# A change to a kernel

A Trainium2 kernel in Tile. Each change is traced through the code before it is run; then its result is given, and at the end why.

## The inputs

From the reference program:

~~~python
D_MODEL = 1024
BATCH = 1
SEQ = 256
DEPTH = 2
GRID_W = 64
CTX_LEN = 256
HEAD_DIM = 64
ATTN_WIDTH = D_MODEL // 2
N_Q_HEADS = ATTN_WIDTH // HEAD_DIM
N_KV_HEADS = N_Q_HEADS // 4
GQA_GROUP = N_Q_HEADS // N_KV_HEADS
KV_WIDTH = N_KV_HEADS * HEAD_DIM
POOL_WINDOWS = (2, 4, 8, 16)
N_POOL_GROUPS = len(POOL_WINDOWS)
POOL_WIDTH = D_MODEL // 4
POOL_GROUP = POOL_WIDTH // N_POOL_GROUPS
N_FOURIER_GROUPS = 4
FOURIER_WIDTH = D_MODEL // 4
FOURIER_GROUP = FOURIER_WIDTH // N_FOURIER_GROUPS
MIX_WIDTH = ATTN_WIDTH + POOL_WIDTH + FOURIER_WIDTH
Q_END = ATTN_WIDTH
K_END = Q_END + KV_WIDTH
KV_END = K_END + KV_WIDTH
POOL_END = KV_END + POOL_WIDTH
IN_WIDTH = POOL_END + FOURIER_WIDTH
D_FF = -(-8 * D_MODEL // (3 * 256)) * 256
Q_BLOCK = 128
ROPE_THETA = 10000.0
EPS = 1e-6
DEPTH_2 = 1
D_MIX = D_MODEL
D_ATT = D_MIX // 2
ATT_HEAD_DIM = 64
ATT_HEADS = D_ATT // ATT_HEAD_DIM
D_MLSTM = D_MIX - D_ATT
MLSTM_HEADS = 4
MLSTM_HEAD_DIM = D_MLSTM // MLSTM_HEADS
def setup_inputs(seed=0):
    out = dict(first_inputs(seed))
    for name, value in second_inputs(seed + 1).items():
        if name != "x":
            out[name + "_2"] = value
    return out
def setup_inputs(seed=0):
    import zlib
    import numpy as np
    out = dict(_drawn_inputs(seed))
    spreads = {}
    factors = {'b_ada': 2.732,
     'g_mix': 4.772,
     'g_ffn': 2.847,
     'q_gain': 8.0,
     'k_gain': 8.0,
     'pool_scale': 6.508,
     'b_ada_2': 3.596,
     'norm1_g_2': 8.0,
     'conv_b_2': 64.0,
     'attn_out_g_2': 8.0,
     'mlstm_out_g_2': 8.0,
     'norm2_g_2': 8.0,
     'b_rg_2': 8.0,
     'b_re_2': 34.337,
     'norm_f_g_2': 8.755}
    for name, (base, spread) in spreads.items():
        noise = np.random.default_rng([zlib.crc32(name.encode()), seed]).standard_normal(out[name].shape)
        drawn = base * np.exp(spread * noise) if base else spread * noise
        out[name] = jnp.asarray(drawn.astype(out[name].dtype))
    for name, factor in factors.items():
        out[name] = (out[name] * factor).astype(out[name].dtype)
    return out
~~~

## The kernel

This version passes the check below. Parts that the changes do not touch are left out, as marked.

~~~python
from contextlib import ExitStack
import concourse.bass as bass
import concourse.tile as tile
from concourse import mybir
from concourse.bass import ds
from concourse._compat import with_exitstack
F32 = mybir.dt.float32
F32R = mybir.dt.float32r
I32 = mybir.dt.int32
AF = mybir.ActivationFunctionType
OP = mybir.AluOpType
AX = mybir.AxisListType
PSUM = bass.MemoryType.PSUM
D = 1024
KD = 8
FF = 22
FBLK = ((0, 8), (8, 7), (15, 7))
EPS = 1e-6
DEPTH = 2
CAP = 32
TWO_PI = (6.28125, 0.0019350051879882812, 3.019916050561733e-07)
INV_2PI = 0.15915494309189535
HALF_PI = 1.5707963267948966
PI_IN = 3.1415925
MAGIC = 12582912.0
COLS = {}
_n = 0
for _name, _w in (
    [(f"b_ada{l}", 48) for l in range(DEPTH)]
    + [(f"g_mix{l}", 8) for l in range(DEPTH)]
    + [(f"g_ffn{l}", 8) for l in range(DEPTH)]
    + [(f"q_gain{l}", 1) for l in range(DEPTH)]
    + [(f"k_gain{l}", 1) for l in range(DEPTH)]
    + [(f"pool_scale{l}", 2) for l in range(DEPTH)]
    + [("b_ada2", 48), ("norm1_g", 8), ("norm2_g", 8), ("norm_f_g", 8), ("conv_w", 32), ("conv_b", 8),
       ("attn_g", 4), ("mlstm_g", 4), ("b_gate", 1), ("invf", 1), ("sign", 1)]
):
    COLS[_name] = (_n, _w)
    _n += _w
NCOLS = _n
@with_exitstack
def network(ctx: ExitStack, tc: tile.TileContext, a, out, dbg=None):
    nc = tc.nc
    PE, ACT, DVE, POOL = nc.tensor, nc.scalar, nc.vector, nc.gpsimd
    cst = ctx.enter_context(tc.tile_pool(name="cst", bufs=1))
    rawp = ctx.enter_context(tc.tile_pool(name="rawp", bufs=6))
    psum = ctx.enter_context(tc.tile_pool(name="psum", bufs=1, space=PSUM))
    def load(name, shape, dtype=F32):
        t = cst.tile(shape, dtype, name=name + "_sb", tag=name)
        nc.sync.dma_start(t, a[name])
        return t
    silu_c = load("cvec", [128, 2, KD, 32])
    cols = load("cols", [128, NCOLS])
    ident = load("ident", [128, 128])
    headsel = load("headsel", [128, 2])
    res = cst.tile([128, KD, 256], F32, name="res")
    def r_(k, s):
        return (res if s == 0 else resc)[:, k]
    onescol = cst.tile([128, 1], F32, name="onescol")
    POOL.memset(onescol, 1.0)
    acc2 = cst.tile([128, 256], F32, name="acc2")
    mhalf = cst.tile([128, 16], F32, name="mhalf")
    POOL.memset(mhalf, -0.5)
    def col(name, i=0, n=None):
        o, w = COLS[name]
        return cols[:, o + i:o + i + (n or 1)]
    def colv(name):
        o, w = COLS[name]
        return cols[:, o:o + w]
    raws, turn = [rawp] * 6, [0]
    def more_raw(name, n):
        p = ctx.enter_context(tc.tile_pool(name=name, bufs=n))
        t = turn[0] % len(raws)
        raws[:] = raws[t:] + raws[:t] + [p] * n
        turn[0] = 0
    def raw_load(src, n):
        pool = raws[turn[0] % len(raws)]
        turn[0] += 1
        t = pool.tile([128, 2048], F32, name="raw", tag="raw")
        nc.sync.dma_start(t[:, :n], src)
        return t
    def psmm():
        return psum.tile([128, 512], F32, name="mm", tag="mm", bufs=3)
    def pstp():
        return psum.tile([128, 512], F32, name="tp", tag="tp", bufs=2)
    ACT.activation(silu_c, silu_c, AF.Silu)
    mod = [cst.tile([128, 48, 2], F32, name=f"mod{i}") for i in range(3)]
    def ada(i, j, pool):
        ps = psum.tile([128, 512], F32, name="ada", tag="ada")
        cv = silu_c[:, 0 if i < 2 else 1]
        for u in range(2):
            w = raw_load(a["w_ada"][i, j, u], 2048)
            for g in range(4):
                PE.matmul(ps[32 * g:32 * g + 32, :], cv[:, 4 * u + g, :], w[:, 512 * g:512 * g + 512],
                          start=u == 0, stop=u == 1)
        r = pool.tile([128, 512], F32, name="adar", tag="adar", bufs=1)
        ACT.activation(r, ps, AF.Copy)
        pt = pstp()
        for q in range(4):
            PE.transpose(pt[:, 128 * q:128 * q + 128], r[:, 128 * q:128 * q + 128], ident)
        v = mod[i][:, 4 * j:4 * j + 4, :]
        DVE.reduce_sum(out=v, in_=pt.rearrange("p (q g c) -> p q c g", q=4, g=4)[:, :, 0:2, :], axis=AX.X)
        b = col(f"b_ada{i}", 4 * j, 4)
        DVE.tensor_tensor(out=v, in0=v, in1=b[:, :, None].to_broadcast([128, 4, 2]), op=OP.add)
    def ada_dve(i, j, pool):
        nv = 2 if i < 2 else 1
        accs = [pool.tile([128, 512], F32, name=f"dv{c}", tag=f"dv{c}", bufs=1) for c in range(nv)]
        for u in range(2):
            w = raw_load(a["w_ada"][i, j, u], 2048)
            for g in range(4):
                for c, ac in enumerate(accs):
                    sc, ws = silu_c[:, 0 if i < 2 else 1, 4 * u + g, c:c + 1], w[:, 512 * g:512 * g + 512]
                    if u + g == 0:
                        DVE.tensor_scalar(ac, ws, sc, None, op0=OP.mult)
                    else:
                        DVE.scalar_tensor_tensor(ac, ws, sc, ac, op0=OP.mult, op1=OP.add)
        for c, ac in enumerate(accs):
            pt = pstp()
            for q in range(4):
                PE.transpose(pt[:, 128 * q:128 * q + 128], ac[:, 128 * q:128 * q + 128], ident)
            v = mod[i][:, 4 * j:4 * j + 4, c]
            DVE.reduce_sum(out=v, in_=pt.rearrange("p (q t) -> p q t", q=4), axis=AX.X)
            DVE.tensor_tensor(out=v, in0=v, in1=col(f"b_ada{i}", 4 * j, 4), op=OP.add)
    def scale_half(t, i, sec, gname, h):
        s = slice(4 * h, 4 * h + 4)
        DVE.scalar_tensor_tensor(t[:, s], mod[i][:, 8 * sec + 4 * h:8 * sec + 4 * h + 4, :], 1.0,
                                 colv(gname)[:, s, None].to_broadcast([128, 4, 2]), op0=OP.add, op1=OP.mult)
    def scale_cols(i, sec, gname):
        t = cst.tile([128, KD, 2], F32, name=f"A{i}_{sec}")
        for h in range(2):
            scale_half(t, i, sec, gname, h)
        return t
    def split(p, raw, n):
        wh = p.wp.tile([128, 1024], F32R, name="wh", tag="wh")
        wl = p.wp.tile([128, 1024], F32R, name="wl", tag="wl")
        ACT.activation(wh[:, :n], raw, AF.Copy)
        p.count += 1
        eng = POOL if p.share and p.count % p.share == 0 else DVE
        eng.tensor_tensor(out=wl[:, :n], in0=raw, in1=wh[:, :n], op=OP.subtract)
        return wh, wl
    def linear(p, raw, kc, hh, hl, n, first=0):
        wh, wl = split(p, raw, kc * 128)
        ps = psmm()
        for kk in range(kc):
            k = (kk + first) % kc
            s = slice(128 * k, 128 * k + 128)
            for i, (w, h) in enumerate(((wh, hh), (wh, hl), (wl, hh))):
                PE.matmul(ps[:, :n], w[:, s], h[k][:, :n],
                          start=kk == 0 and i == 0, stop=kk == kc - 1 and i == 2)
        return ps
    def rstd_bc(p, acc, n):
        nt = n // 128
        pt = pstp()
        for c in range(nt):
            PE.matmul(pt[:, c:c + 1], acc[:, 128 * c:128 * c + 128], onescol, start=True, stop=True)
        ms = p.wk.tile([128, 4], F32, name="ms")
        DVE.tensor_scalar(ms[:, :nt], pt[:, :nt], 1.0 / D, EPS, op0=OP.mult, op1=OP.add)
        rs = p.wk.tile([128, 4], F32, name="rs")
        POOL.tensor_tensor(out=rs[:, :nt], in0=ms[:, :nt], in1=mhalf[:, :nt], op=OP.pow)
        bc = pstp()
        for c in range(nt):
            PE.transpose(bc[:, 128 * c:128 * c + 128], rs[:, c:c + 1].to_broadcast([128, 128]), ident)
        return bc
    def sq_acc(p, acc, k, parts):
        c = slice(256 * parts[0], 256 * parts[-1] + 256)
        sq = acc if k == 0 else p.wk.tile([128, p.n], F32, name="sq", tag="sq", bufs=2)
        for s in parts:
            ACT.activation(sq[:, 256 * s:256 * s + 256], r_(k, s), AF.Square)
        if k:
            DVE.tensor_tensor(out=acc[:, c], in0=acc[:, c], in1=sq[:, c], op=OP.add)
    def new_acc(p):
        return p.wk.tile([128, p.n], F32, name="acc", tag="acc", bufs=1)
    def htiles(p):
        return (p.hp.tile([128, p.n], F32R, name="hh", tag="hh"), p.hp.tile([128, p.n], F32R, name="hl", tag="hl"))
    def modulated(p, acc, n, A, i, sec, mid=None):
        bc = rstd_bc(p, acc, n)
        hh, hl = [], []
        for k in range(KD):
            if k == 4 and mid:
                mid()
            t = p.wk.tile([128, p.n], F32, name="t", tag="t")
            h1, h2 = htiles(p)
            for s in range(n // 256):
                c = slice(256 * s, 256 * s + 256)
                sh = mod[i][:, 8 * sec + k, s:s + 1]
                DVE.scalar_tensor_tensor(t[:, c], r_(k, s), A[:, k, s:s + 1], bc[:, c], op0=OP.mult, op1=OP.mult)
                ACT.activation(h1[:, c], t[:, c], AF.Identity, bias=sh)
                DVE.scalar_tensor_tensor(h2[:, c], t[:, c], sh, h1[:, c], op0=OP.add, op1=OP.subtract)
            hh.append(h1)
            hl.append(h2)
        return hh, hl
    def split_act(p, src, n, scale=None, dst=None):
        h1, h2 = dst or htiles(p)
        if scale is None:
            ACT.activation(h1[:, :n], src, AF.Copy)
            DVE.tensor_tensor(out=h2[:, :n], in0=src, in1=h1[:, :n], op=OP.subtract)
        else:
            ACT.activation(h1[:, :n], src, AF.Copy, scale=scale)
            DVE.scalar_tensor_tensor(h2[:, :n], src, scale, h1[:, :n], op0=OP.mult, op1=OP.subtract)
        return h1, h2
    todo = [(i, j) for i in range(3) for j in (0, 2, 1, *range(3, 12))]
    def fill(p, n, last=99, how=ada):
        for _ in range(n):
            if todo and todo[0] < (last, 0):
                how(*todo.pop(0), p.wk)
    class Pools:
        share = count = 0
    with ExitStack() as b1:
        hp = b1.enter_context(tc.tile_pool(name="hp", bufs=8))
        ap_ = b1.enter_context(tc.tile_pool(name="actp", bufs=20))
        wp = b1.enter_context(tc.tile_pool(name="wp", bufs=3))
        wk = b1.enter_context(tc.tile_pool(name="wk", bufs=2))
        c1 = b1.enter_context(tc.tile_pool(name="c1", bufs=1))
        resc = c1.tile([128, KD, 256], F32, name="resc")
        def load1(name, shape, src=None):
            t = c1.tile(shape, F32, name=name + "_sb", tag=name)
            nc.sync.dma_start(t, a[name] if src is None else src)
            return t
        P1 = Pools()
        P1.hp, P1.wp, P1.wk, P1.n = hp, wp, wk, 512
        nc.sync.dma_start(res, a["xT"])
        nc.sync.dma_start(resc, a["ctxT"])
        acc = new_acc(P1)
        for s in range(2):
            for k in range(KD):
                sq_acc(P1, acc, k, (s,))
        fill(P1, 2)
        A1 = cst.tile([128, KD, 2], F32, name="A0_1")
        scale_half(A1, 0, 1, "g_mix0", 0)
        first = []
        def second():
            first.append(raw_load(a["w_in"][0, 0], 2048))
            fill(P1, 2)
            scale_half(A1, 0, 1, "g_mix0", 1)
        hh, hl = modulated(P1, acc, 512, A1, 0, 0, second)
        for l in range(DEPTH):
            n = 512 if l == 0 else 256
            ns = n // 256
            if l:
                hh, hl = modulated(P1, acc, 512, scale_cols(l, 1, f"g_mix{l}"), l, 0)
                fill(P1, 2)
            if dbg is not None and f"h{l}" in dbg:
                for k in range(KD):
                    nc.sync.dma_start(dbg[f"h{l}"][:, k], hh[k].bitcast(F32))
            def project(u):
                raw = first.pop() if first else raw_load(a["w_in"][l, u], 2048)
                for e in range(2):
                    i = 2 * u + e
                    m = 512 if i in (0, 1) else n
                    yield i, m, linear(P1, raw[:, 1024 * e:1024 * e + 1024], KD, hh, hl, m)
            def head_norm(ps, m, gain):
                t = ap_.tile([128, 512], F32, name="qt", tag="a")
                sq = wk.tile([128, 512], F32, name="sq")
                ACT.activation(t[:, :m], ps[:, :m], AF.Copy)
                ACT.activation(sq[:, :m], ps[:, :m], AF.Square)
                mc = m // 128
                pt = pstp()
                for c in range(mc):
                    PE.matmul(pt[:, 2 * c:2 * c + 2], sq[:, 128 * c:128 * c + 128], headsel, start=True, stop=True)
                st = wk.tile([128, 2, 8], F32, name="st")
                DVE.tensor_scalar(st[:, 0, :2 * mc], pt[:, :2 * mc], EPS, None, op0=OP.add)
                POOL.tensor_tensor(out=st[:, 1, :2 * mc], in0=st[:, 0, :2 * mc], in1=mhalf[:, :2 * mc], op=OP.pow)
                return t, st, m, gain
            def head_norm2(t, st, m, gain):
                mc = m // 128
                stw = wk.tile([128, 4, 128], F32, name="stw", tag="sq")
                DVE.tensor_copy(stw[:, :mc].rearrange("p a (b c) -> p a b c", b=2),
                                st[:, 1, :2 * mc].rearrange("p (a b) -> p a b", b=2)[:, :, :, None]
                                .to_broadcast([128, mc, 2, 64]))
                bc = pstp()
                for c in range(mc):
                    PE.transpose(bc[:, 128 * c:128 * c + 128], stw[:, c], ident)
                DVE.scalar_tensor_tensor(t[:, :m], t[:, :m], gain, bc[:, :m], op0=OP.mult, op1=OP.mult)
                sw = wk.tile([128, 256], F32, name="sw")
                DVE.stream_shuffle(sw, t[:, :256], [(x + 16) % 32 for x in range(32)])
                DVE.tensor_tensor(out=sw, in0=sw, in1=ropec[:, 1], op=OP.mult)
                DVE.tensor_tensor(out=t[:, :256], in0=t[:, :256], in1=ropec[:, 0], op=OP.mult)
                DVE.tensor_tensor(out=t[:, :256], in0=t[:, :256], in1=sw, op=OP.add)
                return t
            qT, pend = [], []
            for u in range(3):
                for i, m, ps in project(u):
                    if i == 1 and l == 0:
                        ropec = load1("ropec", [128, 2, 256])
                        dftc = load1("dftc", [128, 256])
                        dftt = load1("dftt", [128, 4, 256])
                        icnt = load1("icnt", [128, 2, 256])
                        upad = c1.tile([128, 2, 2, 272], F32, name="upad")
                        POOL.memset(upad, 0.0)
                    if pend:
                        qT.append(head_norm2(*pend.pop()))
                    if i == 1:
                        vT = ap_.tile([128, 512], F32, name="vT", tag="a")
                        ACT.activation(vT, ps, AF.Copy)
                        pt = pstp()
                        for c in range(4):
                            PE.transpose(pt[:, 128 * c:128 * c + 128], vT[:, 128 * c:128 * c + 128], ident)
                        vtok = ap_.tile([128, 512], F32, name="vtok", tag="a")
                        DVE.tensor_copy(vtok, pt)
                    else:
                        pend.append(head_norm(ps, m, col(f"q_gain{l}" if i else f"k_gain{l}")))
            wpool = load1("wpool", [128, 2, 128], a["wpool"][l])
            wfour = load1("wfour", [128, 2, 128], a["wfour"][l])
            for i, m, ps in project(3):
                if pend:
                    qT.append(head_norm2(*pend.pop()))
                for s in range(ns):
                    ACT.activation(upad[:, i - 6, s, 8:264], ps[:, 256 * s:256 * s + 256], AF.Copy)
            kT = qT.pop(0)
            mh, ml = [None] * KD, [None] * KD
            for i in range(4):
                po = psmm()
                for s in range(ns):
                    nk = 512 if s == 0 else 256
                    k0 = 0 if s == 0 else 256
                    PT = {}
                    for b in range(2):
                        r = slice(64 * b, 64 * b + 64)
                        pT = [ap_.tile([128, 2, 256], F32, name="pT", tag="a") for _ in range(nk // 256)]
                        for t in range(2):
                            sc = psum.tile([128, 512], F32, name="sc", tag="sc", bufs=2)
                            q0 = 256 * s + 128 * t
                            PE.matmul(sc[:, :nk], qT[i][r, q0:q0 + 128], kT[r, k0:k0 + nk], start=True, stop=True)
                            mx = wk.tile([128, 4], F32, name="mx", bufs=4)
                            DVE.reduce_max(out=mx[:, 0:1], in_=sc[:, :nk], axis=AX.X)
                            DVE.tensor_scalar(mx[:, 1:2], mx[:, 0:1], -0.125, None, op0=OP.mult)
                            p = wk.tile([128, 512], F32, name="p")
                            ACT.activation(p[:, :nk], sc[:, :nk], AF.Exp, bias=mx[:, 1:2], scale=0.125,
                                           accum_out=mx[:, 2:3])
                            DVE.reciprocal(mx[:, 3:4], mx[:, 2:3])
                            DVE.tensor_scalar(p[:, :nk], p[:, :nk], mx[:, 3:4], None, op0=OP.mult)
                            pt = pstp()
                            for c in range(nk // 128):
                                PE.transpose(pt[:, 128 * c:128 * c + 128], p[:, 128 * c:128 * c + 128], ident)
                            for c in range(nk // 256):
                                ACT.activation(pT[c][:, :, 128 * t:128 * t + 128],
                                               pt[:, 256 * c:256 * c + 256].rearrange("p (c q) -> p c q", q=128),
                                               AF.Copy)
                        PT[b] = pT
                    for c in range(nk // 128):
                        for b in range(2):
                            vc = k0 // 128 + c
                            PE.matmul(po[64 * b:64 * b + 64, 256 * s:256 * s + 256],
                                      vtok[:, 128 * vc + 64 * b:128 * vc + 64 * b + 64], PT[b][c // 2][:, c % 2, :],
                                      start=c == 0, stop=c == nk // 128 - 1)
                dst = [ap_.tile([128, 512], F32R, name="ma", tag="a") for _ in range(2)]
                mh[i], ml[i] = split_act(P1, po[:, :n], n, dst=dst)
                fill(P1, 2 - l)
            uf = []
            for i, m, ps in project(4):
                t = ap_.tile([128, 512], F32, name="uf", tag="a")
                ACT.activation(t[:, :n], ps[:, :n], AF.Copy)
                uf.append(t)
            for z in range(2):
                d = wk.tile([128, 2, 256], F32, name="pd", tag="t")
                s2 = wk.tile([128, 2, 272], F32, name="s2", tag="p")
                s4 = wk.tile([128, 2, 272], F32, name="s4", tag="p")
                U = upad[:, z]
                DVE.tensor_tensor(out=s2[:, :ns, 1:272], in0=U[:, :ns, 0:271], in1=U[:, :ns, 1:272], op=OP.add)
                DVE.tensor_tensor(out=s4[:, :ns, 2:271], in0=s2[:, :ns, 1:270], in1=s2[:, :ns, 3:272], op=OP.add)
                lo, hi = s2, s4
                if z == 1:
                    DVE.tensor_tensor(out=s2[:, :ns, 4:269], in0=s4[:, :ns, 2:267], in1=s4[:, :ns, 6:271], op=OP.add)
                    DVE.tensor_tensor(out=s4[:, :ns, 8:265], in0=s2[:, :ns, 4:261], in1=s2[:, :ns, 12:269], op=OP.add)
                for r, src in ((slice(0, 64), lo), (slice(64, 128), hi)):
                    DVE.tensor_tensor(out=d[r, :ns], in0=src[r, :ns, 8:264],
                                      in1=icnt[r, z, None, :].to_broadcast([64, ns, 256]), op=OP.mult)
                DVE.tensor_tensor(out=d[:, :ns], in0=d[:, :ns], in1=U[:, :ns, 8:264], op=OP.subtract)
                ps = psmm()
                PE.matmul(ps[:, :n], wpool[:, z], d.rearrange("p a b -> p (a b)")[:, :n], start=True, stop=True)
                mh[4 + z], ml[4 + z] = split_act(P1, ps[:, :n], n, col(f"pool_scale{l}", z))
            for z in range(2):
                ab = [ap_.tile([128, 2, 256], F32, name="ab", tag="a") for _ in range(ns)]
                for s in range(ns):
                    pa = psmm()
                    for c in range(2):
                        o = 256 * s + 128 * c
                        PE.matmul(pa[:, 256 * c:256 * c + 256], uf[z][:, o:o + 128], dftc, start=True, stop=True)
                    DVE.tensor_copy(ab[s], pa.rearrange("p (c x) -> p c x", c=2))
                pf = psmm()
                for s in range(ns):
                    for c in range(2):
                        for w in range(2):
                            PE.matmul(pf[:, 256 * s:256 * s + 256], ab[s][:, c, 128 * w:128 * w + 128],
                                      dftt[:, 2 * w + c], start=c == 0 and w == 0, stop=c == 1 and w == 1)
                ft = wk.tile([128, 512], F32, name="t")
                ACT.activation(ft[:, :n], pf[:, :n], AF.Copy)
                ps = psmm()
                PE.matmul(ps[:, :n], wfour[:, z], ft[:, :n], start=True, stop=True)
                mh[6 + z], ml[6 + z] = split_act(P1, ps[:, :n], n)
            if dbg is not None and f"m{l}" in dbg:
                for k in range(KD):
                    nc.sync.dma_start(dbg[f"m{l}"][:, k, :n], mh[k][:, :n].bitcast(F32))
            acc = new_acc(P1)
            for u in range(4):
                raw = raw_load(a["w_out"][l, u], 2048)
                for e in range(2):
                    k = 2 * u + e
                    ps = linear(P1, raw[:, 1024 * e:1024 * e + 1024], KD, mh, ml, n, first=4)
                    for s in range(ns):
                        c = slice(256 * s, 256 * s + 256)
                        DVE.scalar_tensor_tensor(r_(k, s), ps[:, c], mod[l][:, 16 + k, s:s + 1], r_(k, s),
                                                 op0=OP.mult, op1=OP.add)
                    sq_acc(P1, acc, k, range(ns))
            A2 = scale_cols(l, 4, f"g_ffn{l}")
            fh, fl = modulated(P1, acc, n, A2, l, 3)
            fill(P1, 2)
            acc = new_acc(P1)
            for bi, (f0, fn) in enumerate(FBLK):
                ah, al = [], []
                for f in range(f0, f0 + fn):
                    raw = raw_load(a["w_gu"][l, f], 2048)
                    pg = linear(P1, raw[:, 0:1024], KD, fh, fl, n)
                    sg = wk.tile([128, 512], F32, name="sg", tag="t")
                    ACT.activation(sg[:, :n], pg[:, :n], AF.Silu)
                    pu = linear(P1, raw[:, 1024:2048], KD, fh, fl, n)
                    DVE.tensor_tensor(out=sg[:, :n], in0=sg[:, :n], in1=pu[:, :n], op=OP.mult)
                    h1 = ap_.tile([128, 512], F32R, name="ah", tag="a")
                    h2 = ap_.tile([128, 512], F32R, name="al", tag="a")
                    ACT.activation(h1[:, :n], sg[:, :n], AF.Copy)
                    DVE.tensor_tensor(out=h2[:, :n], in0=sg[:, :n], in1=h1[:, :n], op=OP.subtract)
                    ah.append(h1)
                    al.append(h2)
                    if l == 0 and f % 2:
                        fill(P1, 1, 2, ada_dve)
                for u in range(4):
                    w = fn * 128
                    raw = raw_load(a[f"w_dn{bi}"][l, u], 2 * w)
                    for e in range(2):
                        k = 2 * u + e
                        ps = linear(P1, raw[:, w * e:w * e + w], fn, ah, al, n)
                        for s in range(ns):
                            c = slice(256 * s, 256 * s + 256)
                            DVE.scalar_tensor_tensor(r_(k, s), ps[:, c], mod[l][:, 40 + k, s:s + 1], r_(k, s),
                                                     op0=OP.mult, op1=OP.add)
                        if bi == len(FBLK) - 1 and l == 0:
                            sq_acc(P1, acc, k, (0, 1))
    A1 = scale_cols(2, 1, "norm1_g")
    more_raw("rawp2", 3)
    with ExitStack() as b2:
        P2 = Pools()
        P2.hp = b2.enter_context(tc.tile_pool(name="hp2", bufs=12))
        P2.wp = b2.enter_context(tc.tile_pool(name="wp2", bufs=2))
        P2.wk = wk = b2.enter_context(tc.tile_pool(name="wk2", bufs=2))
        P2.n, P2.share = 256, 3
        c2 = b2.enter_context(tc.tile_pool(name="c2", bufs=1))
        def load2(name, shape, src=None):
            t = c2.tile(shape, F32, name=name + "_sb", tag=name)
            nc.sync.dma_start(t, a[name] if src is None else src)
            return t
        acc = new_acc(P2)
        for k in range(KD):
            sq_acc(P2, acc, k, (0,))
        posi = c2.tile([128, 256], I32, name="posi")
        nc.sync.dma_start(posi, bass.AP(tensor=a["pos"].tensor, offset=a["pos"].offset, ap=[[0, 128], [1, 256]]))
        ang = c2.tile([128, 256], F32, name="ang")
        DVE.tensor_copy(ang, posi)
        DVE.tensor_scalar(ang, ang, colv("invf"), None, op0=OP.mult)
        rope2 = c2.tile([128, 2, 256], F32, name="rope2")
        for i, (shift, quarter) in enumerate(((0.25, HALF_PI), (0.0, 0.0))):
            kf = wk.tile([128, 256], F32, name="kf", tag="t")
            r = rope2[:, i]
            DVE.tensor_scalar(kf, ang, INV_2PI, shift, op0=OP.mult, op1=OP.add)
            DVE.tensor_scalar(kf, kf, MAGIC, MAGIC, op0=OP.add, op1=OP.subtract)
            DVE.scalar_tensor_tensor(r, kf, -TWO_PI[0], ang, op0=OP.mult, op1=OP.add)
            for c in TWO_PI[1:]:
                DVE.scalar_tensor_tensor(r, kf, -c, r, op0=OP.mult, op1=OP.add)
            if quarter:
                DVE.tensor_scalar(r, r, quarter, None, op0=OP.add)
            DVE.tensor_scalar(r, r, PI_IN, -PI_IN, op0=OP.min, op1=OP.max)
            ACT.activation(r, r, AF.Sin)
        DVE.tensor_scalar(rope2[:, 1], rope2[:, 1], colv("sign"), None, op0=OP.mult)
        cmask = load2("cmask", [128, 384])
        tmask = load2("tmask", [128, 128])
        wgate = load2("wgate", [128, 512])
        sel4 = c2.tile([4, 4, 128], F32, name="sel4")
        nc.sync.dma_start(sel4, a["sel4"])
        ones4 = c2.tile([4, 256], F32, name="ones4")
        POOL.memset(ones4, 1.0)
        hh, hl = modulated(P2, acc, 256, A1, 2, 0)
        fill(P2, 2)
        gw = split(P2, wgate, 512)
        pg = psmm()
        for k in range(KD):
            s = slice(64 * k, 64 * k + 64)
            for i, (w, h) in enumerate(((0, hh), (0, hl), (1, hh))):
                PE.matmul(pg[0:64, 0:256], gw[w][:, s], h[k], start=k == 0 and i == 0, stop=k == KD - 1 and i == 2)
        R = c2.tile([4, 5, 256], F32, name="rows")
        ig, fr, af, lf, cum = (R[:, i] for i in range(5))
        bb, Mt, mt = ig, fr, af
        bg = colv("b_gate")
        ACT.activation(ig, pg[0:4, 0:256], AF.Identity, bias=bg[0:4])
        ACT.activation(fr, pg[32:36, 0:256], AF.Identity, bias=bg[32:36])
        ACT.activation(af, fr, AF.Abs)
        ACT.activation(af, af, AF.Exp, scale=-1.0)
        ACT.activation(af, af, AF.Ln, bias=1.0)
        DVE.scalar_tensor_tensor(lf, fr, 0.0, af, op0=OP.min, op1=OP.subtract)
        c0, c1_ = slice(0, 128), slice(128, 256)
        for c in (c0, c1_):
            DVE.tensor_tensor_scan(cum[:, c], ones4[:, c], lf[:, c], 0.0, op0=OP.mult, op1=OP.add)
        DVE.tensor_tensor(out=bb, in0=ig, in1=cum, op=OP.subtract)
        DVE.tensor_tensor_scan(Mt[:, c0], ones4[:, c0], bb[:, c0], 0.0, op0=OP.mult, op1=OP.max)
        m1 = c2.tile([4, 1], F32, name="m1")
        DVE.tensor_tensor(out=m1, in0=Mt[:, 127:128], in1=cum[:, 127:128], op=OP.add)
        DVE.tensor_tensor_scan(Mt[:, c1_], ones4[:, c1_], bb[:, c1_], m1, op0=OP.mult, op1=OP.max)
        DVE.tensor_tensor(out=mt, in0=cum, in1=Mt, op=OP.add)
        b0p = lf[:, c0]
        DVE.tensor_scalar(b0p, bb[:, c0], cum[:, 127:128], None, op0=OP.add)
        pc = pstp()
        for i, src in enumerate((bb[:, c0], bb[:, c1_], b0p, mt[:, c0], mt[:, c1_])):
            PE.transpose(pc[:, 4 * i:4 * i + 4], src, ident[0:4, 0:4])
        mc = c2.tile([128, 5, 4], F32, name="mcols")
        DVE.tensor_copy(mc, pc[:, 0:20].rearrange("p (a b) -> p a b", b=4))
        def pair(u):
            raw = raw_load(a["w_in2"][u], 2048)
            for e in range(2):
                yield 2 * u + e, linear(P2, raw[:, 1024 * e:1024 * e + 1024], KD, hh, hl, 256)
        def tokmajor(name, dst):
            ps = [psmm(), psmm()]
            for u in range(2):
                raw = raw_load(a[name][u], 2048)
                for e in range(2):
                    wh, wl = split(P2, raw[:, 1024 * e:1024 * e + 1024], 1024)
                    for kk in range(2):
                        k = 4 * u + 2 * e + kk
                        s = slice(512 * kk, 512 * kk + 512)
                        for t in range(2):
                            tt = slice(128 * t, 128 * t + 128)
                            for i, (h, w) in enumerate(((hh, wh), (hl, wh), (hh, wl))):
                                PE.matmul(ps[t], h[k][:, tt], w[:, s], start=k == 0 and i == 0,
                                          stop=k == KD - 1 and i == 2)
            for t in range(2):
                ACT.activation(dst[:, t], ps[t], AF.Copy)
        qk_a = c2.tile([128, 8, 256], F32, name="qk_a")
        for u in range(4, 8):
            for i, ps in pair(u):
                t = qk_a[:, i - 8]
                ACT.activation(t, ps[:, 0:256], AF.Copy)
                sw = wk.tile([128, 256], F32, name="sw")
# ... lines 540 to 543 left out
        v_a = c2.tile([128, 2, 512], F32, name="v_a")
        tokmajor("w_va", v_a)
        yh, yl = [None] * KD, [None] * KD
        araw = c2.tile([128, 4, 256], F32, name="araw")
        rsum = c2.tile([128, 2, 8], F32, name="rsum")
        s16 = c2.tile([128, 16], F32, name="s16")
        for i in range(4):
            po = psmm()
            PT = []
            for b in range(2):
                r = slice(64 * b, 64 * b + 64)
                sc = psum.tile([128, 512], F32, name="sc", tag="sc", bufs=2)
                PE.matmul(sc[:, 0:128], qk_a[r, i, 0:128], qk_a[r, 4 + i, 0:128], start=True, stop=True)
                PE.matmul(sc[:, 128:384], qk_a[r, i, 128:256], qk_a[r, 4 + i, 0:256], start=True, stop=True)
                p = wk.tile([128, 384], F32, name="p")
                DVE.tensor_tensor(out=p, in0=sc[:, 0:384], in1=cmask, op=OP.add)
                mx = wk.tile([128, 2], F32, name="mx", bufs=4)
# ... lines 561 to 569 left out
                pT = wk.tile([128, 384], F32, name=f"pT{b}")
# ... lines 571 to 579 left out
            sq = wk.tile([128, 256], F32, name="sq2", tag="sq")
# ... lines 581 to 590 left out
        DVE.tensor_scalar(s16, s16, EPS, None, op0=OP.add)
        POOL.tensor_tensor(out=s16, in0=s16, in1=mhalf, op=OP.pow)
        DVE.tensor_tensor(out=rs, in0=rs, in1=s16, op=OP.mult)
        for i in range(4):
            stw = wk.tile([128, 2, 128], F32, name="stw", tag="sq")
# ... lines 596 to 603 left out
        qk_m = c2.tile([128, 8, 256], F32, name="qk_m")
        for u in range(4):
            for i, ps in pair(u):
                up = wk.tile([128, 260], F32, name="up", tag="sq")
                POOL.memset(up[:, 0:4], 0.0)
                ACT.activation(up[:, 4:260], ps[:, 0:256], AF.Copy)
                cw = lambda j: col("conv_w", 8 * j + i)
                t = wk.tile([128, 256], F32, name="cv", tag="t")
# ... lines 612 to 615 left out
        v_m = c2.tile([128, 2, 512], F32, name="v_m")
        tokmajor("w_vm", v_m)
        o_m = c2.tile([128, 4, 256], F32, name="o_m")
# ... lines 619 to 622 left out
        nraw = c2.tile([128, 4, 256], F32, name="nraw")
        st2 = c2.tile([128, 2, 2, 4], F32, name="st2")
        for h in range(4):
            pb = pstp()
            PE.matmul(pb[:, 0:256], sel4[:, h], Mt, start=True, stop=True)
            dm = wk.tile([128, 384], F32, name="dm", tag="p")
# ... lines 629 to 632 left out
            ps = psum.tile([128, 512], F32, name="sc", tag="sc", bufs=2)
            PE.matmul(ps[:, 0:256], qk_m[:, 4 + h, c0], qk_m[:, h], start=True, stop=True)
            PE.matmul(ps[:, 256:384], qk_m[:, 4 + h, c1_], qk_m[:, h, c1_], start=True, stop=True)
            sd = wk.tile([128, 384], F32, name="sd")
# ... lines 637 to 646 left out
            if h % 2:
                fill(P2, 1)
            ACT.activation(nraw[:, h], pn[:, 0:256], AF.Copy)
            sq = wk.tile([128, 256], F32, name="sq2", tag="sq")
# ... lines 651 to 654 left out
        s8 = c2.tile([128, 4, 8], F32, name="s8")
# ... lines 656 to 662 left out
        DVE.tensor_scalar(t8, t8, 1.0 / 128, EPS, op0=OP.mult, op1=OP.add)
        POOL.tensor_tensor(out=t8, in0=t8, in1=mhalf[:, 0:8], op=OP.pow)
        DVE.tensor_tensor(out=r8, in0=r8, in1=t8, op=OP.mult)
        for h in range(4):
# ... lines 667 to 672 left out
            yh[4 + h], yl[4 + h] = split_act(P2, hm, 256)
        if dbg is not None and "y2" in dbg:
            nc.sync.dma_start(dbg["y2"][:, 0:4], araw)
            nc.sync.dma_start(dbg["y2"][:, 4:8], nraw)
        for u in range(4):
            raw = raw_load(a["w_out2"][u], 2048)
            for e in range(2):
                k = 2 * u + e
                ps = linear(P2, raw[:, 1024 * e:1024 * e + 1024], KD, yh, yl, 256)
                DVE.scalar_tensor_tensor(res[:, k], ps[:, 0:256], mod[2][:, 16 + k, 0:1], res[:, k],
                                         op0=OP.mult, op1=OP.add)
                sq_acc(P2, acc2, k, (0,))
    late = ctx.enter_context(tc.tile_pool(name="late", bufs=1))
    XG = late.tile([128, KD, 1024], F32, name="XG")
    h2T = late.tile([128, KD, 256], F32, name="h2T")
    rk = late.tile([128, 2, 32], F32, name="rk")
    wt = late.tile([128, 2, 4, 8], F32, name="wt")
    cnt = late.tile([128, 33], I32, name="cnt")
    iota = late.tile([128, 40], F32, name="iota")
# ... lines 692 to 694 left out
    P3.wk = wk = ctx.enter_context(tc.tile_pool(name="wk3", bufs=1))
    P3.n = 256
    br = ExitStack()
    c3 = br.enter_context(tc.tile_pool(name="c3", bufs=1))
    if True:
        def load3(name, shape):
            t = c3.tile(shape, F32, name=name + "_sb", tag=name)
            nc.sync.dma_start(t, a[name])
            return t
# ... lines 704 to 709 left out
        for k in range(KD):
            t = wk.tile([128, 256], F32, name="t", tag="sq", bufs=2)
            DVE.scalar_tensor_tensor(t, res[:, k], A2[:, k, 0:1], bc[:, 0:256], op0=OP.mult, op1=OP.mult)
            ACT.activation(h2T[:, k], t, AF.Identity, bias=mod[2][:, 24 + k, 0:1])
        pl = pstp()
        for t in range(2):
# ... lines 716 to 718 left out
        lg = c3.tile([128, 2, 36], F32, name="lg")
        DVE.tensor_tensor(out=lg, in0=pl[:, 0:72].rearrange("p (a b) -> p a b", b=36),
                          in1=rbias[:, None, :].to_broadcast([128, 2, 36]), op=OP.add)
        hk = c3.tile([128, 2, 1024], F32R, name="hk")
        hr = c3.tile([128, 2, 1024], F32R, name="hr")
        for t in range(2):
            for q in range(2):
                pt = psum.tile([128, 512], F32, name="sc", tag="sc", bufs=2)
# ... lines 727 to 731 left out
        def small(name, *shape):
            return c3.tile([128, *shape], F32, name=name)
        def first_max(x, n, name):
            m = small(name + "m", 2)
            DVE.reduce_max(out=m, in_=x, axis=AX.X)
            o = small(name, 2, n)
            DVE.tensor_tensor(out=o, in0=x, in1=m[:, :, None].to_broadcast([128, 2, n]), op=OP.is_equal)
            DVE.tensor_tensor(out=o, in0=o, in1=iota[:, None, 32:32 + n].to_broadcast([128, 2, n]), op=OP.mult)
            km = small(name + "k", 2)
            DVE.reduce_max(out=km, in_=o, axis=AX.X)
            DVE.tensor_tensor(out=o, in0=o, in1=km[:, :, None].to_broadcast([128, 2, n]), op=OP.is_equal)
            return o, m
# ... lines 744 to 751 left out
        E = small("E", 2, 4, 8)
# ... lines 753 to 767 left out
        def outer(o, e):
            DVE.tensor_tensor(out=o, in0=goh[:, :, :, None].to_broadcast([128, 2, 4, 8]),
                              in1=e[:, :, None, :].to_broadcast([128, 2, 4, 8]), op=OP.mult)
# ... lines 771 to 788 left out
        def slots(t, e0, n, o):
            DVE.tensor_tensor(out=o.rearrange("p (e s) -> p e s", s=32),
                              in0=rk[:, t, e0:e0 + n, None].to_broadcast([128, n, 32]),
                              in1=iota[:, None, 0:32].to_broadcast([128, n, 32]), op=OP.is_equal)
        def gather(q):
            OH = c3.tile([128, 2, 512], F32R, name="OH")
# ... lines 795 to 807 left out
        def scatter_matrix(q):
            o = wk.tile([128, 2, 128], F32, name="ohw", tag="sq", bufs=2)
# ... lines 810 to 817 left out
            WT = wk.tile([128, 256], F32, name="WT")
            DVE.tensor_copy(WT, pt[:, 0:256])
            return WT
        gather(0)
        if dbg is not None and "h2" in dbg:
            nc.sync.dma_start(dbg["h2"], h2T)
    def overflow():
        with ExitStack() as bo:
            ov = bo.enter_context(tc.tile_pool(name="ov", bufs=1))
            dr = bo.enter_context(tc.tile_pool(name="ovd", bufs=1, space=bass.MemoryType.DRAM))
            wo = ov.tile([128, 2, 32], F32, name="wo")
# ... lines 829 to 832 left out
            wrow = ov.tile([32, 256], F32, name="wrow")
            DVE.tensor_copy(wrow, pt[0:32, 0:256])
            wd = dr.tile([8, 4, 256], F32, name="wd")
            nc.sync.dma_start(wd.rearrange("q e t -> (q e) t"), wrow)
            w13 = ov.tile([128, KD, 2, 128], F32, name="w13")
            w2 = ov.tile([128, 4, 256], F32, name="w2")
            wb = ov.tile([128, 256], F32, name="wb")
            act = ov.tile([128, 4, 256], F32, name="act")
            with tc.For_i(0, 8) as q:
                for e in range(4):
                    p, j = divmod(e, 2)
                    n = nc.values_load(cnt[0:1, ds(q * 4 + e, 1)], min_val=0, max_val=256)
                    with tc.If(n > CAP):
# ... lines 846 to 858 left out
                        for k in range(KD):
# ... lines 860 to 866 left out
                            for f in range(4):
                                PE.matmul(ps[:, 0:256], w2[:, f, o:o + 128], act[:, f], start=f == 0, stop=f == 3)
                            DVE.scalar_tensor_tensor(res[:, k], ps[:, 0:256], mod[2][:, 40 + k, 0:1],
                                                     res[:, k], op0=OP.mult, op1=OP.add)
    if True:
        most = nc.values_load(cnt[0:1, 32:33], min_val=0, max_val=256)
        acc = new_acc(P3)
        for q in range(8):
# ... lines 875 to 884 left out
            WT = scatter_matrix(q)
            g = wk.tile([128, 512], F32, name="g")
# ... lines 887 to 891 left out
            aT = wk.tile([128, 512], F32, name="aT")
            DVE.tensor_copy(aT, pt)
            py = [psum.tile([128, 512], F32, name="sc", tag="sc", bufs=2) for _ in range(2)]
            y = wk.tile([128, 2, 512], F32, name="y", tag="y", bufs=2)
            for m in range(2):
# ... lines 897 to 910 left out
                for c in range(2):
# ... lines 912 to 915 left out
                    for e in range(2):
                        k = 4 * m + 2 * c + e
                        DVE.scalar_tensor_tensor(res[:, k], po[:, 256 * e:256 * e + 256], mod[2][:, 40 + k, 0:1],
                                                 res[:, k], op0=OP.mult, op1=OP.add)
                        if q == 7:
# ... lines 921 to 928 left out
        for c in range(2):
            o = wk.tile([128, 4, 256], F32, name="o", tag="y", bufs=2)
# ... lines 931 to 935 left out
def layout(inp):
    import numpy as np
    f = lambda n: np.asarray(inp[n])
    A = {}
# ... lines 940 to 949 left out
    def ntiles(w, per=2):
        k, n = w.shape
        w = w.reshape(k // 128, 128, n // (128 * per), per, 128)
        return w.transpose(2, 1, 3, 0, 4).reshape(n // (128 * per), 128, -1)
# ... lines 954 to 963 left out
    def put(name, v):
        o, w = COLS[name]
        cols[:, o:o + w] = v
    for l in range(DEPTH):
# ... lines 968 to 970 left out
        put(f"q_gain{l}", np.tile(f("q_gain")[l], 2)[:, None])
        put(f"k_gain{l}", np.tile(f("k_gain")[l], 2)[:, None])
# ... lines 973 to 1008 left out
    def blockdiag(w):
        o = np.zeros((DEPTH, 128, 2, 128), np.float32)
        for g in range(4):
            r = 64 * (g % 2)
            o[:, r:r + 64, g // 2, r:r + 64] = w[:, g]
        return o
# ... lines 1015 to 1051 left out
def kernel(**inputs):
# ... lines 1053 to 1057 left out
    args = {k[:-3]: nc.dram_tensor(k, v.shape, mybir.dt.from_np(v.dtype), kind="ExternalInput").ap()
            for k, v in arrays.items()}
    out = nc.dram_tensor("out", (128, KD, 256), F32, kind="ExternalOutput").ap()
# ... lines 1061 to 1065 left out
~~~

## The check

Each version is built for the chip and then run in the instruction-level simulator with its race detector on. The run must end, and the outputs must be finite and agree with the reference within bounds. A version can fail by a data race, a semaphore race, a deadlock, NaN or inf, wrong values, a read of memory that it has not written, or a refusal by the build. The simulator fills memory that was never written with NaN and refuses most reads of bytes that still belong to an earlier tile. Tile gives a tile its slot at its first write; tiles of one tag take their slots in the order in which the code first writes them, while other ready work may be reordered; a deadlock over slots is found when the kernel is built.

## Change 1, to the kernel above

~~~diff
--- before.py
+++ after.py
@@ -17,6 +17,7 @@
 FBLK = ((0, 8), (8, 7), (15, 7))
 EPS = 1e-6
 DEPTH = 2
+FILL1 = (3, 7, 11, 13, 17, 19)
 CAP = 32
 TWO_PI = (6.28125, 0.0019350051879882812, 3.019916050561733e-07)
 INV_2PI = 0.15915494309189535
@@ -85,6 +86,7 @@
         return psum.tile([128, 512], F32, name="tp", tag="tp", bufs=2)
     ACT.activation(silu_c, silu_c, AF.Silu)
     mod = [cst.tile([128, 48, 2], F32, name=f"mod{i}") for i in range(3)]
+    POOL.memset(mod[2], 0.0)
     def ada(i, j, pool):
         ps = psum.tile([128, 512], F32, name="ada", tag="ada")
         cv = silu_c[:, 0 if i < 2 else 1]
@@ -345,7 +347,7 @@
                                       start=c == 0, stop=c == nk // 128 - 1)
                 dst = [ap_.tile([128, 512], F32R, name="ma", tag="a") for _ in range(2)]
                 mh[i], ml[i] = split_act(P1, po[:, :n], n, dst=dst)
-                fill(P1, 2 - l)
+                fill(P1, 1 + i % 2, 1)
             uf = []
             for i, m, ps in project(4):
                 t = ap_.tile([128, 512], F32, name="uf", tag="a")
@@ -421,8 +423,10 @@
                     DVE.tensor_tensor(out=h2[:, :n], in0=sg[:, :n], in1=h1[:, :n], op=OP.subtract)
                     ah.append(h1)
                     al.append(h2)
-                    if l == 0 and f % 2:
-                        fill(P1, 1, 2, ada_dve)
+                    if f % 2 and (l == 0 or f in FILL1):
+                        fill(P1, 1, l + 2, ada_dve)
+                if l == 0 and bi == 0:
+                    fill(P1, 1, 2, ada_dve)
                 for u in range(4):
                     w = fn * 128
                     raw = raw_load(a[f"w_dn{bi}"][l, u], 2 * w)
~~~

### Trace

1. The diff, in order.
   - `FILL1 = (3, 7, 11, 13, 17, 19)`: a Python tuple only.
   - `POOL.memset(mod[2], 0.0)`: writes the SBUF tile `mod2`, [128, 48, 2] F32, from GpSimd.
   - Attention fill: `2 - l` becomes `1 + i % 2` with `last=1`. It touches `raw`, `ada`, `adar`, `tp` and `mod`.
   - Gate/up loop: `ada_dve` calls now run at l=1 too, with limit `l + 2`. They touch `raw`, `dv0`, `dv1`, `tp` and `mod`.
   - One more `ada_dve` fill after block 0 at l=0, with the same tags.

2. Queue for layer 0. `todo` has 36 entries, in the order j = 0, 2, 1, 3..11 for each i. `fill(P1, 2)` takes (0,0),(0,2); `second` takes (0,1),(0,3). Attention trips i=0..3 now take 1, 2, 1, 2: (0,4); (0,5),(0,6); (0,7); (0,8),(0,9). The old code took eight, so (0,10),(0,11) move later. Section s covers columns 8s..8s+7, which is j = 2s and 2s+1.

3. Does a layer-0 reader come before its moved writer? The w_out update reads `mod[l][:, 16 + k, ...]`, j=4,5: done. `scale_cols(l, 4, ...)` reads j=8,9: done at trip i=3. The shift of section 3 reads j=6,7: done. Section 5 (`40 + k`) is first read in the first w_dn loop, and `fill(P1, 2)` after `modulated` takes (0,10),(0,11) with the default `last=99` before it. Every writer precedes its reader in program order, and Tile derives the waits from that.

4. Is `mod[1]` complete before l=1? Twelve entries remain for i=1. Block 0 gives f=1,3,5,7 (4), the new line gives 1 (total 5), block 1 gives f=9,11,13 (8), block 2 gives f=15,17,19,21 (12). The limit (2,0) admits exactly (1,0)..(1,11). The added line is what brings 11 up to 12; `scale_cols(1, 1, ...)` and its shift read j=0 to 3, which the fills at f=1,3,5,7 have written.

5. Queue at l=1. `fill(P1, 2)` after `modulated` takes (2,0),(2,2) with `ada`. In attention `todo[0]` is (2,1), not below (1,0), so nothing is taken. After the FFN `modulated`, (2,1),(2,3) go through `ada`. Then f=3,7,11,13,17,19, all odd, give six `ada_dve` calls with limit (3,0): (2,4)..(2,9). `fill(P2, 2)` takes (2,10),(2,11); the `h % 2` fills find an empty list. All 36 are used.

6. Are the `mod[2]` readers covered? `A1 = scale_cols(2, 1, ...)` needs j=2,3 and the shift needs j=0,1: written at l=1. `16 + k` (j=4,5) and `24 + k` (j=6,7) come from the DVE calls. `40 + k` (j=10,11) comes from the P2 fill, ahead of the final block.

7. `ada_dve` with i=2 is new: nv=1, so it writes only `mod[i][:, 4 * j:4 * j + 4, c]` at c=0. Does anything read column 1 for j=4..9? `scale_half` reads `mod[i][:, ..., :]`, both columns, so a section 4 scale would read it. The memset put 0.0 there, and (0+1)·g is finite. Printed users of the scale and of `mod[2]` take `0:1`, and `modulated` at n=256 has s=0 only. The later `A2` line is left out.

8. Is c=0 the right value? `ada` uses `silu_c[:, 1]` as the stationary operand and keeps columns 0:2; its column 0 comes from `silu_c[:, 1, k, 0]`. `ada_dve` uses `silu_c[:, 1, 4 * u + g, 0:1]` with the same weight slice, sums k on DVE, then sums partitions by transpose and `reduce_sum`. Same sum, fp32; the bias slice matches.

9. Memset order and legality: GpSimd writing SBUF is legal. The later `reduce_sum` on DVE overlaps it; Tile tracks that write-after-write. `mod2` is its own `cst` tile, so the earlier first write displaces nothing.

10. Slots: `dv0`/`dv1` have one buffer. The f=7 fill and the new one run back to back; the second `dv0` waits for the first's four transposes, which need only `tp` and already traced data. `raw` loads are consumed inside each call, so no held tile waits on a later one. Block 0's 16 `ah`/`al` tiles fit 20 slots. No new tag, hence no space growth. The printed `more_raw` call rotates a list of identical `rawp` entries, so there the changed `turn` is immaterial.

11. Weighing: counts, column coverage and slot order all come out consistent. The riskiest access is the two-column read of `mod[2]` where only column 0 is computed; `POOL.memset(mod[2], 0.0)` closes it. A pass is expected.

Verdict before the run: it passes the check (chance of passing: 95 in 100).

### Result

The version passed the check.

## Why change 1 passed

A near version read memory that it had not written, or went out of bounds:

~~~text
RuntimeError: Attempt to read data for sbuf tensor mod2_81 (id: 16) accessed memory that's partially uninitialized
~~~

From that version to this one:

~~~diff
--- before.py
+++ after.py
@@ -87,4 +87,5 @@
     ACT.activation(silu_c, silu_c, AF.Silu)
     mod = [cst.tile([128, 48, 2], F32, name=f"mod{i}") for i in range(3)]
+    POOL.memset(mod[2], 0.0)
     def ada(i, j, pool):
         ps = psum.tile([128, 512], F32, name="ada", tag="ada")
~~~

The easiest place to break was `mod[2]`. At l=1 the new `FILL1` trips send (2,4) to (2,9) through `ada_dve`. For i=2, `nv = 2 if i < 2 else 1` gives 1, so `v = mod[i][:, 4 * j:4 * j + 4, c]` writes only column 0 of rows 16 to 39. `scale_half` reads `mod[i][:, 8 * sec + 4 * h:8 * sec + 4 * h + 4, :]`, both columns. The matmul path `ada` had written both through `[:, :, 0:2, :]`.

`POOL.memset(mod[2], 0.0)` gives column 1 its bytes. The near version differs by that line alone and stopped with "sbuf tensor mod2_81 (id: 16) accessed memory that's partially uninitialized", which fits a two-column read over a one-column write. The message names no reading instruction. Likely it is the `norm2_g` scale of section 4 (rows 32 to 39), whose call is among the left-out lines. The printed `scale_cols(2, 1, "norm1_g")` reads rows 8 to 15, which `ada` fills.

The rule is the check's: a version can fail by a read of memory that it has not written, even if the value is unused. The printed later use takes `A2[:, k, 0:1]`, so the zeros do not enter it.

The re-paced queue also holds: six attention fills reach (0,9), and 4+1+3+4 = 12 FFN fills complete `mod[1]`.

On a chip. No chip run of this version is shown, and a pass in the simulator leaves that open.

The trace in hindsight. The forecast was right, and by the real cause: step 7 found the one-column write, the two-column read and the memset that closes it.

One statement in step 7 is false: "Printed users of the scale and of `mod[2]` take `0:1`". The printed `A1 = scale_cols(2, 1, "norm1_g")` reads both columns through `:`. It is safe because (2,2) and (2,3) go through `ada`.

The recounts agree: six attention entries, twelve for layer 1, six in `FILL1`, 36 in all.

Step 7 left the `A2` call open as a left-out line. The near run settles that some reader does touch unwritten bytes of `mod2`, and the pass settles that the memset covers them; which instruction reads stays likely only.

To carry over. When work on a tile moves from a routine that writes all its columns to one that writes fewer, check every reader's slice of that tile, including columns whose values are later unused, and find who writes them first.
